# A change to a kernel

A Trainium2 kernel in Tile for eight cores. Each change is traced through the code before it is run; then its result is given, and at the end why.

## The inputs

From the reference program:

~~~python
D_MODEL = 2048
BATCH = 1
SEQ = 512
DEPTH = 1
NSA_HEADS = 8
NSA_KV_GROUPS = 2
NSA_HG = NSA_HEADS // NSA_KV_GROUPS
NSA_DK = 128
NSA_WIDTH = NSA_HEADS * NSA_DK
KV_W = NSA_KV_GROUPS * NSA_DK
CMP_BLOCK = 32
CMP_STRIDE = 16
SEL_BLOCK = 64
SEL_TOPN = 16
WINDOW = 512
Q_BLOCK = 128
FORCE = 1e4
NEG = -1e30
RET_HEADS = 4
RET_DK = 256
RET_DV = 256
RET_WIDTH = RET_HEADS * RET_DV
RET_CHUNK = 128
ROPE_BASE = 10000.0
GN_EPS = 1e-6
MIX_WIDTH = NSA_WIDTH + RET_WIDTH
T5_BUCKETS = 32
T5_MAX_DIST = 128
D_FF = 4 * D_MODEL
NORM_EPS = 1e-6
IN_SIZES = [NSA_WIDTH, 6 * KV_W, 3 * NSA_HEADS, RET_HEADS * RET_DK, RET_HEADS * RET_DK, RET_WIDTH, RET_WIDTH]
D_IN = sum(IN_SIZES)
IN_OFFSETS = np.cumsum(IN_SIZES)[:-1].tolist()
kernel_name = "hymba_nsa_retention_sandwich_block"
_drawn_inputs = setup_float32
def setup_float32(seed: int = 0) -> dict:
    key = jax.random.key(0)
    ks = jax.random.split(key, 20)
    f32 = jnp.float32
    def nrm(k, shape, scale):
        return jax.random.normal(k, shape, f32) * scale
    def gain(k):
        return 1.0 + nrm(k, (DEPTH, D_MODEL), 0.05)
    LDK = CMP_BLOCK * NSA_DK
    return {
        "x": nrm(ks[0], (BATCH, SEQ, D_MODEL), 1.0),
        "norm_mix_pre": gain(ks[1]),
        "w_in": nrm(ks[2], (DEPTH, D_MODEL, D_IN), D_MODEL ** -0.5),
        "cmp_pe_k": nrm(ks[3], (DEPTH, CMP_BLOCK, NSA_DK), 0.1),
        "cmp_w1_k": nrm(ks[4], (DEPTH, LDK, NSA_DK), LDK ** -0.5),
        "cmp_b1_k": nrm(ks[5], (DEPTH, NSA_DK), 0.02),
        "cmp_w2_k": nrm(ks[6], (DEPTH, NSA_DK, NSA_DK), NSA_DK ** -0.5),
        "cmp_pe_v": nrm(ks[7], (DEPTH, CMP_BLOCK, NSA_DK), 0.1),
        "cmp_w1_v": nrm(ks[8], (DEPTH, LDK, NSA_DK), LDK ** -0.5),
        "cmp_b1_v": nrm(ks[9], (DEPTH, NSA_DK), 0.02),
        "cmp_w2_v": nrm(ks[10], (DEPTH, NSA_DK, NSA_DK), NSA_DK ** -0.5),
        "t5_bias": nrm(ks[11], (T5_BUCKETS, NSA_HEADS), 0.2),
        "w_out": nrm(ks[12], (DEPTH, MIX_WIDTH, D_MODEL), MIX_WIDTH ** -0.5),
        "norm_mix_post": gain(ks[13]),
        "norm_mlp_pre": gain(ks[14]),
        "w_up": nrm(ks[15], (DEPTH, D_MODEL, D_FF), D_MODEL ** -0.5),
        "w_down": nrm(ks[16], (DEPTH, D_FF, D_MODEL), D_FF ** -0.5),
        "norm_mlp_post": gain(ks[17]),
    }
def setup_float32(seed=0):
    import zlib
    import numpy as np
    out = dict(_drawn_inputs(seed))
    spreads = {}
    factors = {'cmp_pe_k': 8.0, 'cmp_b1_k': 56.422, 'cmp_b1_v': 7.102}
    for name, (base, spread) in spreads.items():
        noise = np.random.default_rng([zlib.crc32(name.encode()), seed]).standard_normal(out[name].shape)
        drawn = base * np.exp(spread * noise) if base else spread * noise
        out[name] = __import__('jax').numpy.asarray(drawn.astype(out[name].dtype))
    for name, factor in factors.items():
        out[name] = (out[name] * factor).astype(out[name].dtype)
    return out
def setup_inputs():
    return {k: jnp.asarray(v).astype(jnp.bfloat16) for k, v in setup_float32(0).items()}
~~~

## The kernel

This version passes the check below.

~~~python
import math
from contextlib import ExitStack
import numpy as np
import ml_dtypes
import concourse.bass as bass
import concourse.tile as tile
from concourse import mybir
from concourse.replica_groups import get_cc_xor_peer_info
from concourse.kernels.custom_comms.operand import DstId, remote_transfer
BF = mybir.dt.bfloat16
F32 = mybir.dt.float32
AF = mybir.ActivationFunctionType
OP = mybir.AluOpType
AX = mybir.AxisListType
W8 = ("core_a", "core_b", "hbm")
GROUPS = [list(range(8))]
D = 2048
KT = 16
def input_shard_spec():
    return {
        "t5_bias": (None, W8),
        "w_up": (None, None, W8),
        "w_down": (None, W8, None),
    }
def _bf(a):
    return np.ascontiguousarray(np.asarray(a, np.float32).astype(ml_dtypes.bfloat16))
def _consts():
    c = {}
    c["ident"] = _bf(np.eye(128))
    c["anti"] = _bf(np.eye(128)[::-1])
    rel = 511 - np.arange(1024)
    n = np.maximum(rel, 0)
    nf = np.maximum(n, 1).astype(np.float32)
    large = 16 + (np.log(nf / np.float32(16)) / np.float32(np.log(8.0)) * np.float32(16)).astype(np.int32)
    bucket = np.where(n < 16, n, np.minimum(large, 31))
    bucket = np.where(rel < 0, 32, bucket)
    c["onehot"] = _bf(np.arange(33)[:, None] == bucket[None, :])
    f = np.arange(128)
    inv = 10000.0 ** (-2.0 * f / 256.0)
    ang = np.arange(512)[None, :] * inv[:, None]
    c["rope"] = _bf(np.concatenate([np.cos(ang), np.sin(ang)], axis=1))
    lg = np.log(1.0 - np.exp2(-5.0 - np.arange(4)))
    diff = np.arange(512)[None, :] - np.arange(128)[:, None]
    c["decay"] = _bf(np.where(diff[None] >= 0, np.exp(np.maximum(diff, 0)[None] * lg[:, None, None]), 0.0) / 16.0)
    sel = np.zeros((128, 2, 32), np.float32)
    for j in range(2):
        for p in range(128):
            sel[p, j, j * 16 + p % 16] = 1.0
    c["sel"] = _bf(sel.reshape(128, 64))
    c["gsum"] = np.ascontiguousarray((np.arange(128)[:, None] % 16 == np.arange(128)[None, :] % 16).astype(np.float32))
    c["rowok"] = np.ascontiguousarray((np.arange(128) >= 31).astype(np.float32)[:, None])
    return c
def kernel(tc, ins, outs):
    ET = mybir.EngineType
    with tc.manual_schedule(engines={ET.PE, ET.Activation, ET.DVE, ET.Pool, ET.SP}):
        _kernel(tc, ins, outs)
def _kernel(tc, ins, outs):
    nc = tc.nc
    out = outs[0]
    C = _consts()
    T = {k: nc.inline_tensor(v, name="kc_" + k) for k, v in C.items()}
    x = ins["x"]
    w_in = ins["w_in"]
    V = nc.vector
    A = nc.scalar
    G = nc.gpsimd
    MMf = nc.tensor.matmul
    TP = nc.tensor.transpose
    COL = {}
    def open_col(names_dsts):
        cx = tc.collective(replica_groups=GROUPS, shared_outs=[d for _, d in names_dsts], sems=len(names_dsts), stream="main")
        cc = cx.__enter__()
        for i, (n, d) in enumerate(names_dsts):
            COL[n] = (cc, cc.sems[i], d)
        return cx
    def send(name, src, pattern, sizes=None, a2a=False):
        cc, sem, dst = COL[name]
        kw = {"rearrange": pattern} if a2a else {"repeat": pattern, "sizes": sizes}
        inc = cc.remote_dma_broadcast_einops(dst, src, remote_sem=sem, **kw)
        cc.wait_inc(sem, inc, acquire=[dst])
    def send_pair(name, src):
        cc, sem, dst = COL[name]
        for arm in tc.SwitchCoreId([mybir.EngineType.Pool], n=128):
            to = get_cc_xor_peer_info(arm.logical, 1)
            cc.remote_dma(dst, src, remote_sem=sem, pid=to.peer_pid, routing_id=to.peer_routing_id, dma_engine_mask=to.peer_dma_mask)
        cc.wait_inc(sem, 16, acquire=[dst])
    def send_quad(name, src, slots):
        cc, sem, dst = COL[name]
        for arm in tc.SwitchCoreId([mybir.EngineType.Pool], n=128):
            tos = [get_cc_xor_peer_info(arm.logical, i) for i in range(4)]
            cc.remote_dma_fused([remote_transfer(dst_ids=[DstId(rid=to.peer_routing_id, pnc=to.peer_pid) for to in tos], dma_engine_mask=0xFFFF,
                                                 remote_sem=sem.sem, src=src, dsts=[slots[arm.logical % 4]] * 4)])
        cc.wait_inc(sem, 64, acquire=[dst])
    def after(dma, inst):
        tc.add_manual_dep(dma.ins, inst.ins.name, mybir.DependencyInfo(mybir.DependencyClass.Sync, mybir.DependencyReason.DATA), reason="pace the weight loads")
    st = ExitStack()
    with st:
        def pool(name, side=None):
            return tc.sbuf_pool(name=name, bufs=1, side=side, reuse_waits="tile")
        P = st.enter_context(pool("pers"))
        PS = st.enter_context(tc.tile_pool(name="psum", bufs=1, space=bass.MemoryType.PSUM))
        DR = st.enter_context(tc.tile_pool(name="dram", bufs=1, space=bass.MemoryType.DRAM))
        def mm():
            return PS.tile([128, 512], F32, name="mm", tag="mm", bufs=5)
        def trp(shape):
            return PS.tile(shape, BF, name="tr", tag="tr", bufs=2)
        def acc():
            return PS.tile([128, 512], F32, name="acc", tag="acc", bufs=1)
        def cp(eng, o, i):
            if eng is A:
                return A.copy(o, i)
            return eng.tensor_copy(o, i)
        warm = P.tile([128, 512], BF, name="warm")
        V.memset(warm[:], 0.0)
        eps = P.tile([128, 1], F32, name="eps")
        V.memset(eps[:], 1e-6)
        eps2 = P.tile([128, 1], F32, name="eps2")
        A.activation(eps2[:], eps[:], AF.Copy)
        ident = P.tile([128, 128], BF, name="ident")
        anti = P.tile([128, 128], BF, name="anti")
        sel = P.tile([128, 64], BF, name="sel")
        gsum = P.tile([128, 128], F32, name="gsum")
        mhalf = P.tile([128, 4], F32, name="mhalf")
        V.memset(mhalf[:], -0.5)
        wup = [P.tile([128, KT, 256], BF, name=f"wup{f}") for f in range(3)]
        wout = P.tile([128, 2, D], BF, name="wout")
        gains = {n: P.tile([128, 256], BF, name=n) for n in ("norm_mix_post", "norm_mlp_pre", "norm_mlp_post")}
        gpost, gmlp, gfin = gains["norm_mix_post"], gains["norm_mlp_pre"], gains["norm_mlp_post"]
        xs = P.tile([128, 4, 256], BF, name="xs")
        x1 = P.tile([128, 4, 256], F32, name="x1")
        ysc = [P.tile([128, 4, 512], BF, name=f"ysc{i}", tag="y", bufs=4) for i in range(4)]
        rs = [P.tile([128, D], BF, name=f"rs{t}") for t in range(4)]
        xst = ExitStack()
        X = xst.enter_context(pool("xch"))
        rb = X.tile([128, 512], F32, name="rb")
        rst = ExitStack()
        R = rst.enter_context(pool("proj", side="right"))
        xtst = ExitStack()
        XT = xtst.enter_context(pool("xtp"))
        gpre16 = R.tile([16, 128], BF, name="gpre16")
        S = nc.sync
        S.dma_start(out=gpre16[:], in_=ins["norm_mix_pre"][0, :].rearrange("(k p) -> k p", p=128))
        S.dma_start(out=ident[:], in_=T["ident"][:, :])
        xt = XT.tile([128, 4, D], BF, name="xt")
        xo = XT.tile([128, 1024], BF, name="xo")
        for t in range(4):
            S.dma_start(out=xt[:, t, 0:1024], in_=x[0, t * 128:(t + 1) * 128, 0:1024])
        pid = nc.partition_id()
        hd = pid // 2
        par = pid % 2
        qd = pid % 4
        gsl = pid // 4
        W = {n: R.tile([128, KT, 67 if n == "cmp" else (256 if n == "kq" else 128)], BF, name="w_" + n) for n in ("kv", "kq", "vr", "cmp", "qa", "gr")}
        def wsl(off, n):
            return w_in[0, :, bass.ds(off, n)].rearrange("(k p) c -> p k c", p=128)
        rope = ysc[0][:, 0:2, :].rearrange("p a b -> p (a b)")
        onehot = ysc[0][0:33, 2:4, :].rearrange("p a b -> p (a b)")
        w1 = R.tile([64, 32, 128], BF, name="w1")
        peT = R.tile([64, 32], BF, name="peT")
        tbl = R.tile([33, 1], BF, name="tbl")
        V.memset(tbl[32:33, :], -1e30)
        decay = X.tile([128, 512], BF, name="decay")
        rowok = X.tile([128, 1], F32, name="rowok")
        w2 = X.tile([128, 2, 128], BF, name="w2")
        b1 = X.tile([128, 2], BF, name="b1")
        def load_kq(h):
            S.dma_start(out=W["kq"][:, h * 8:h * 8 + 8, :], in_=w_in[0, h * 1024:(h + 1) * 1024, bass.ds(3608 - 1024 * par + hd * 256, 256)].rearrange("(k p) c -> p k c", p=128))
        load_kq(0)
        for t in range(4):
            S.dma_start(out=xt[:, t, 1024:2048], in_=x[0, t * 128:(t + 1) * 128, 1024:2048])
        for h in range(2):
            S.dma_start(out=xo[h * 64:(h + 1) * 64, :], in_=x[0, bass.ds(pid * 64, 64), h * 1024:(h + 1) * 1024])
        load_kq(1)
        S.dma_start(out=tbl[0:32, :], in_=ins["t5_bias"][:, :], allow_slow_non_contiguous=True)
        S.dma_start(out=onehot, in_=T["onehot"][:, :])
        S.dma_start(out=W["vr"][:], in_=wsl(pid * 128 + 4632, 128))
        S.dma_start(out=rope, in_=T["rope"][:, :])
        pe = R.tile([32, 64], BF, name="pe")
        for i, nm in enumerate("kv"):
            S.dma_start(out=pe[:, i * 32:(i + 1) * 32], in_=ins["cmp_pe_" + nm][0][:, bass.ds(qd * 32, 32)])
        load_kv = S.dma_start(out=W["kv"][:], in_=wsl(qd * 256 + gsl * 128 + 1536, 128))
        S.dma_start(out=anti[:], in_=T["anti"][:, :])
        S.dma_start(out=decay[:], in_=T["decay"][bass.ds(hd, 1), :, :].rearrange("o p c -> (o p) c"))
        S.dma_start(out=rowok[:], in_=T["rowok"][:, :])
        for i, nm in enumerate("kv"):
            S.dma_start(out=w2[:, i, :], in_=ins["cmp_w2_" + nm][0])
            S.dma_start(out=b1[:, i:i + 1], in_=ins["cmp_b1_" + nm][0, :].rearrange("(p o) -> p o", o=1), allow_slow_non_contiguous=True)
        identf = R.tile([128, 128], F32, name="identf")
        onesf = R.tile([128, 128], F32, name="onesf")
        gpref = R.tile([128, KT], F32, name="gpref")
        hT = R.tile([128, KT, 512], BF, name="hT")
        rbs = R.tile([128, 64], F32, name="rbs")
        rb3 = rb[:].rearrange("p (r c) -> p r c", r=8)
        xsrc1 = X.tile([128, 512], BF, name="xsrc1")
        xdst1 = X.tile([128, 4, 512], BF, name="xdst1")
        xsrh = X.tile([128, 62], BF, name="xsrh")
        xdsth = X.tile([128, 8, 62], BF, name="xdsth")
        xsrc2 = X.tile([128, 2, 512], BF, name="xsrc2")
        xdst2 = X.tile([128, 8, 1024], BF, name="xdst2")
        vsrc = X.tile([128, 4, 128], BF, name="vsrc")
        mv = X.tile([128, 4, 2], F32, name="mv")
        pst = X.tile([128, 4, 2], F32, name="pst")
        xpeer = xdst2[:, 0, :]
        col = open_col([("rb", rb3), ("kq", xpeer), ("kv", xdst1[:]), ("st", pst[:]), ("h", xdsth[:])])
        for i in range(8):
            wp = mm()
            MMf(wp[:], lhsT=warm[:, 0:128], rhs=warm[:], start=True, stop=True)
        V.memset(onesf[:], 1.0)
        V.tensor_copy(identf[:], ident[:])
        gp0 = trp([128, 16])
        TP(gp0[:], gpre16[:], ident[0:16, 0:16])
        V.tensor_copy(gpref[:], gp0[:])
        ss = R.tile([128, 1], F32, name="ss")
        hsel = R.tile([128, 64], F32, name="hsel")
        V.tensor_tensor(hsel[:], identf[:, 0:64], identf[:, 64:128], OP.add)
        junk = XT.tile([128, 1024], BF, name="junk")
        ms = R.tile([64, 1], F32, name="ms")
        dgo = R.tile([64, 64], F32, name="dgo")
        rstd = R.tile([128, 4], F32, name="rstd")
        def own1():
            g = mm()
            MMf(g[0:64, 0:1], lhsT=hsel[:], rhs=ss[:], start=True, stop=True)
            V.tensor_scalar(ms[:], g[0:64, 0:1], 1.0 / D, 1e-6, OP.mult, OP.add)
            G.tensor_tensor(ms[:], ms[:], mhalf[0:64, 0:1], OP.pow)
        def own2():
            V.tensor_scalar(dgo[:], identf[0:64, 0:64], ms[:], None, OP.mult)
            g = mm()
            MMf(g[:, 0:64], lhsT=onesf[0:64, :], rhs=dgo[:], start=True, stop=True)
            after(load_kv, V.tensor_copy(rbs[:], g[:, 0:64]))
            send("rb", rbs[:], "R p c -> S p R c")
        def xtr(t, h, eng, b0=0, b1=8, bank="tr"):
            pt = PS.tile([128, 8, 128], BF, name="xtr", tag=bank, bufs=2 if bank == "tr" else 5)
            for k in range(b0, b1):
                TP(pt[:, k, :], xt[:, t, (h * 8 + k) * 128:(h * 8 + k + 1) * 128], ident[:])
            z = slice(h * 8 + b0, h * 8 + b1)
            if eng is not A:
                eng.tensor_tensor(hT[:, z, t * 128:(t + 1) * 128], pt[:, b0:b1, :], gpref[:, z].unsqueeze(2).to_broadcast([128, b1 - b0, 128]), OP.mult)
            else:
                for k in range(b0, b1):
                    A.activation(hT[:, h * 8 + k, t * 128:(t + 1) * 128], pt[:, k, :], AF.Copy, scale=gpref[:, h * 8 + k:h * 8 + k + 1])
        def kqp(ps, k0, k1, c0=0):
            for k in range(k0, k1):
                MMf(ps[:], lhsT=W["kq"][:, k, c0:c0 + 128], rhs=hT[:, k, :], start=(k == 0), stop=(k == KT - 1))
        xtr(0, 0, V)
        xtr(1, 0, A, bank="mm")
        xtr(2, 0, V)
        xtr(3, 0, A, 5, 8, bank="mm")
        xtr(3, 0, V, 0, 5, bank="mm")
        ps_k0 = mm()
        ps_k1 = mm()
        kqp(ps_k0, 0, 3)
        xtr(0, 1, A, bank="mm")
        kqp(ps_k0, 3, 5)
        xtr(1, 1, V)
        kqp(ps_k0, 5, 8)
        xtr(2, 1, V)
        xtr(3, 1, V, bank="mm")
        A.activation(junk[:], xo[:], AF.Square, accum_out=ss[:])
        kqp(ps_k1, 0, 8, 128)
        kqp(ps_k0, 8, 10)
        own1()
        kqp(ps_k0, 10, KT)
        own2()
        kqp(ps_k1, 8, KT, 128)
        xtst.close()
        ast = ExitStack()
        E = ast.enter_context(pool("attn"))
        def proj_part(ps, n, k0, k1, c0=0, m=128):
            for k in range(k0, k1):
                MMf(ps[:m, :], lhsT=W[n][:, k, c0:c0 + m], rhs=hT[:, k, :], start=(k == 0), stop=(k == KT - 1))
        wr = R.tile([1, 1024], BF, name="wr")
        for n in range(2):
            wp = mm()
            MMf(wp[0:1, :], lhsT=tbl[:], rhs=onehot[:, n * 512:(n + 1) * 512], start=True, stop=True)
            A.copy(wr[:, n * 512:(n + 1) * 512], wp[0:1, :])
        wrd = DR.tile([1, 1024], BF, name="wrd")
        tt = X.tile([128, 896], BF, name="tt")
        wap = wrd[:]
        A.dma_start(out=wrd[:], in_=wr[:])
        ps_v = mm()
        def vproj(t):
            for k in range(KT):
                MMf(ps_v[:, t * 128:(t + 1) * 128], lhsT=hT[:, k, t * 128:(t + 1) * 128], rhs=W["vr"][:, k, :], start=(k == 0), stop=(k == KT - 1))
        for t in range(4):
            vproj(t)
        dg = E.tile([128, 4, 128], F32, name="dg")
        G.tensor_tensor(dg[:], rb[:].rearrange("p (t c) -> p t c", t=4), identf[:].unsqueeze(1).to_broadcast([128, 4, 128]), OP.mult)
        for t in range(4):
            A.activation(dg[:, t, :], dg[:, t, :], AF.Copy, accum_out=rstd[:, t:t + 1])
        raw = [ysc[3][:, i, :] for i in range(2)]
        t4 = [ysc[2][:, i, :] for i in range(4)]
        cos, sin = rope[:, 0:512], rope[:, 512:1024]
        V.tensor_tensor(raw[0], ps_k0[:], rb[:], OP.mult)
        V.tensor_tensor(t4[0], raw[0], cos, OP.mult)
        V.tensor_tensor(t4[3], raw[0], sin, OP.mult)
        V.tensor_tensor(raw[1], ps_k1[:], rb[:], OP.mult)
        V.tensor_tensor(t4[1], raw[1], sin, OP.mult)
        V.tensor_tensor(xsrc2[:, 0, :], t4[0], t4[1], OP.subtract)
        V.tensor_tensor(t4[2], raw[1], cos, OP.mult)
        last_kq = V.tensor_tensor(xsrc2[:, 1, :], t4[2], t4[3], OP.add)
        kk_ = ysc[1][:, 0:2, :]
        qq_ = ysc[1][:, 2:4, :]
        comb = ysc[1][:].rearrange("p (s a) c -> p s (a c)", s=2)
        A.copy(comb[:, bass.ds(par, 1), :], xsrc2[:].rearrange("p (o a) b -> p o (a b)", o=1))
        send_pair("kq", xsrc2[:].rearrange("p a b -> p (a b)"))
        after(S.dma_start(out=W["cmp"][:, :, 0:32], in_=wsl(pid * 32 + 1024, 32)), last_kq)
        S.dma_start(out=W["cmp"][:, :, 32:64], in_=wsl(pid * 32 + 1280, 32))
        S.dma_start(out=W["cmp"][:, :, 64:67], in_=wsl(pid * 3 + 2560, 3), allow_slow_non_contiguous=True)
        S.dma_start(out=tt[:], in_=bass.AP(tensor=wap.tensor, offset=wap.offset, ap=[[1, 128], [1, 896]]))
        S.dma_start(out=W["qa"][:], in_=wsl(pid * 128, 128))
        for t in range(4):
            last_v = A.activation(vsrc[:, t, :], ps_v[:, t * 128:(t + 1) * 128], AF.Copy, scale=rstd[:, t:t + 1])
        pp = trp([64, 32])
        TP(pp[:], pe[:], ident[0:32, 0:32])
        A.copy(peT[:], pp[:])
        V.tensor_copy(comb[:, bass.ds(1 - par, 1), :], xpeer.unsqueeze(1))
        ps_kv = mm()
        proj_part(ps_kv, "kv", 0, KT)
        last_kv = V.tensor_tensor(xsrc1[:], ps_kv[:], rb[:], OP.mult)
        send_quad("kv", xsrc1[:], [xdst1[:, u, :] for u in range(4)])
        for i, nm in enumerate("kv"):
            dma = S.dma_start(
                out=w1[i * 32:(i + 1) * 32, :, :],
                in_=ins["cmp_w1_" + nm][0].rearrange("(l d) j -> d l j", d=128)[bass.ds(qd * 32, 32), :, :],
            )
            after(dma, last_kv)
        load_gr = [S.dma_start(out=W["gr"][:, h * 8:h * 8 + 8, :], in_=w_in[0, h * 1024:(h + 1) * 1024, bass.ds(pid * 128 + 5656, 128)].rearrange("(k p) c -> p k c", p=128)) for h in range(2)]
        cmpN = E.tile([128, 4, 67], BF, name="cmpN")
        flat = E.tile([64, 32, 31], BF, name="flat")
        def compress():
            pc_ = trp([64, 512])
            for t in range(4):
                TP(pc_[:, t * 128:(t + 1) * 128], cmpN[:, t, 0:64], ident[:])
            c0 = pc_[:, :]
            srcw = bass.AP(tensor=c0.tensor, offset=c0.offset, ap=[list(c0.ap[0]), [1, 32], [16, 31]])
            V.tensor_tensor(flat[:], srcw, peT[:].unsqueeze(2).to_broadcast([64, 32, 31]), OP.add)
        qT = X.tile([128, 512], BF, name="qT")
        gat = X.tile([128, 4, 3], F32, name="gat")
        vg = E.tile([128, 2, 512], BF, name="vg")
        kvg = xdst1
        def gates():
            A.activation(gat[:], cmpN[:, :, 64:67], AF.Tanh, scale=0.5)
            G.tensor_scalar(gat[:], gat[:], 0.5, 0.5, OP.mult, OP.add)
            G.tensor_tensor(gat[:, 0, 0:1], gat[:, 0, 0:1], rowok[:], OP.mult)
        def vtr():
            pt = trp([128, 2, 512])
            for b in range(2):
                for t in range(4):
                    TP(pt[:, b, t * 128:(t + 1) * 128], kvg[:, 2 * b + 1, t * 128:(t + 1) * 128], ident[:])
            A.copy(vg[:, 0, :], pt[:, 0, :])
            V.tensor_copy(vg[:, 1, :], pt[:, 1, :])
        nmx = E.tile([128, 4, 3], F32, name="nmx")
        sm = E.tile([128, 4, 3], F32, name="sm")
        wb = E.tile([128, 4, 3], F32, name="wb")
        PB, PT = {}, {}
        oT = acc()
        oTa = X.tile([128, 512], BF, name="oTa")
        oTr = X.tile([128, 512], BF, name="oTr")
        def qk(t):
            N = 128 * (t + 1)
            PB[t] = E.tile([128, 2, 512], BF, name="pb", tag="pb", bufs=2)
            pss = []
            for b in range(2):
                ps = mm()
                MMf(ps[:, :N], lhsT=qT[:, t * 128:(t + 1) * 128], rhs=kvg[:, 2 * b, 0:N], start=True, stop=False)
                MMf(ps[:, :N], lhsT=anti[:], rhs=tt[:, 384 - 128 * t:512], start=False, stop=True)
                V.tensor_reduce(nmx[:, t, b + 1:b + 2], ps[:, :N], AX.X, OP.max, negate=True)
                A.activation(PB[t][:, b, :N], ps[:, :N], AF.Exp, bias=nmx[:, t, b + 1:b + 2], accum_out=sm[:, t, b + 1:b + 2])
        def scale(t):
            N = 128 * (t + 1)
            V.reciprocal(wb[:, t, 1:3], sm[:, t, 1:3])
            V.tensor_tensor(wb[:, t, 1:3], wb[:, t, 1:3], gat[:, t, 1:3], OP.mult)
            for b in range(2):
                V.tensor_scalar(PB[t][:, b, :N], PB[t][:, b, :N], wb[:, t, b + 1:b + 2], None, OP.mult)
        def trn(t, eng):
            N = 128 * (t + 1)
            PT[t] = E.tile([128, 2, 512], BF, name="pT", tag="pT", bufs=2)
            pt = trp([128, 2, 512])
            for b in range(2):
                for k in range(t + 1):
                    TP(pt[:, b, k * 128:(k + 1) * 128], PB[t][:, b, k * 128:(k + 1) * 128], ident[:])
            cp(eng, PT[t][:, :, :N], pt[:, :, :N])
        def pv(t):
            if t != 1:
                w_ = 256 if t == 0 else 128
                MMf(oT[:, t * 128:t * 128 + w_], lhsT=warm[:, 0:128], rhs=warm[:, 0:w_], start=True, stop=False)
            for b in range(2):
                for k in range(t + 1):
                    MMf(oT[:, t * 128:(t + 1) * 128], lhsT=vg[:, b, k * 128:(k + 1) * 128], rhs=PT[t][:, b, k * 128:(k + 1) * 128], start=False, stop=False)
        hsum = E.tile([128, 62], F32, name="hsum")
        hb = E.tile([128, 62], F32, name="hb")
        h2_ = E.tile([128, 62], F32, name="h2_")
        gl = E.tile([128, 62], BF, name="gl")
        kc = E.tile([128, 31], BF, name="kc")
        vc = E.tile([31, 128], BF, name="vc")
        pc = E.tile([128, 4, 31], F32, name="pc")
        pcb = E.tile([128, 4, 31], BF, name="pcb")
        pTc = E.tile([31, 512], BF, name="pTc")
        def gelu():
            hg = xdsth[:].rearrange("p (g u) c -> p g c u", g=2)
            V.tensor_reduce(hsum[:], hg[:, bass.ds(gsl, 1), :, :].rearrange("p g c u -> p (g c) u"), AX.X, OP.add)
            V.tensor_tensor(hb[:].rearrange("p (i n) -> p i n", i=2), hsum[:].rearrange("p (i n) -> p i n", i=2),
                            b1[:].unsqueeze(2).to_broadcast([128, 2, 31]), OP.add)
            V.tensor_tensor(h2_[:], hb[:], hb[:], OP.mult)
            V.scalar_tensor_tensor(h2_[:], h2_[:], 1.0 / 0.044715, hb[:], OP.add, OP.mult)
        def gelu2():
            A.activation(h2_[:], h2_[:], AF.Tanh, scale=0.044715 * math.sqrt(2.0 / math.pi))
        def gelu3():
            V.scalar_tensor_tensor(gl[:], h2_[:], 1.0, hb[:], OP.add, OP.mult)
        def cmpkv():
            ps = mm()
            MMf(ps[:, 0:31], lhsT=w2[:, 0, :], rhs=gl[:, 0:31], start=True, stop=True)
            A.activation(kc[:], ps[:, 0:31], AF.Copy, scale=0.5)
            ps = mm()
            MMf(ps[0:31, 0:128], lhsT=gl[:, 31:62], rhs=w2[:, 1, :], start=True, stop=True)
            A.activation(vc[:], ps[0:31, 0:128], AF.Copy, scale=0.5)
        def qkc():
            ps = mm()
            for t in range(4):
                o0 = 415 - 128 * t
                MMf(ps[:, 31 * t:31 * t + 31], lhsT=qT[:, t * 128:(t + 1) * 128], rhs=kc[:], start=True, stop=False)
                MMf(ps[:, 31 * t:31 * t + 31], lhsT=anti[:], rhs=tt[:, o0:o0 + 481:16], start=False, stop=True)
            p3 = ps[:, 0:124].rearrange("p (t n) -> p t n", t=4)
            V.tensor_reduce(nmx[:, :, 0], p3, AX.X, OP.max)
            V.tensor_tensor(pc[:], p3, nmx[:, :, 0:1].to_broadcast([128, 4, 31]), OP.subtract)
            A.activation(pc[:], pc[:], AF.Exp)
        def qkc2():
            V.tensor_reduce(sm[:, :, 0], pc[:], AX.X, OP.add)
            V.reciprocal(wb[:, :, 0], sm[:, :, 0])
            V.tensor_tensor(wb[:, :, 0], wb[:, :, 0], gat[:, :, 0], OP.mult)
            V.tensor_tensor(pcb[:], pc[:], wb[:, :, 0:1].to_broadcast([128, 4, 31]), OP.mult)
        def trnc():
            pt = trp([31, 512])
            for t in range(4):
                TP(pt[:, t * 128:(t + 1) * 128], pcb[:, t, :], ident[:])
            A.copy(pTc[:], pt[:])
        def pvc(t, eng):
            z = slice(0, 256) if t == 1 else slice(t * 128, (t + 1) * 128)
            MMf(oT[:, z], lhsT=vc[:], rhs=pTc[:, z], start=False, stop=True)
            cp(eng, oTa[:, z], oT[:, z])
        sT = [E.tile([128, 512 - 128 * m], BF, name=f"sT{m}") for m in range(4)]
        def rscore(m):
            n = 512 - 128 * m
            ps = mm()
            for f in range(2):
                MMf(ps[:, :n], lhsT=kk_[:, f, m * 128:(m + 1) * 128], rhs=qq_[:, f, m * 128:512], start=(f == 0), stop=(f == 1))
            V.tensor_tensor(sT[m][:], ps[:, :n], decay[:, :n], OP.mult)
        ORB = {}
        rr = E.tile([128, 4], F32, name="rr")
        nb = E.tile([128, 4], F32, name="nb")
        ms2 = E.tile([128, 4, 2], F32, name="ms2")
        ro = E.tile([128, 512], F32, name="ro")
        def rout():
            rp = mm()
            for t in range(4):
                z = slice(t * 128, (t + 1) * 128)
                for m in range(t + 1):
                    MMf(rp[:, z], lhsT=sT[m][:, (t - m) * 128:(t - m + 1) * 128], rhs=vsrc[:, m, :], start=(m == 0), stop=(m == t))
            for t in range(4):
                bst = E.tile([128, 6], F32, name="bst", tag="bst", bufs=4)
                V.bn_stats(bst[:], rp[:, t * 128:(t + 1) * 128])
                V.bn_aggr(mv[:, t, :], bst[:])
            A.copy(ro[:], rp[:])
            send_pair("st", mv[:])
        def rrstd():
            V.tensor_tensor(ms2[:], mv[:], pst[:], OP.add)
            V.tensor_tensor(nb[:], mv[:, :, 0], pst[:, :, 0], OP.subtract)
            V.tensor_tensor(nb[:], nb[:], nb[:], OP.mult)
            V.tensor_scalar(nb[:], nb[:], 0.25, 1e-6, OP.mult, OP.add)
            V.scalar_tensor_tensor(rr[:], ms2[:, :, 1], 0.5, nb[:], OP.mult, OP.add)
            G.tensor_tensor(rr[:], rr[:], mhalf[:, 0:4], OP.pow)
        def rrstd2():
            G.tensor_tensor(nb[:], ms2[:, :, 0], rr[:], OP.mult)
            G.tensor_scalar(nb[:], nb[:], -0.5, None, OP.mult)
        def orb(t):
            ORB[t] = E.tile([128, 128], BF, name="orb", tag="orb", bufs=4)
            G.tensor_scalar(ORB[t][:], ro[:, t * 128:(t + 1) * 128], rr[:, t:t + 1], nb[:, t:t + 1], OP.mult, OP.add)
        def rtr(t):
            pt = trp([128, 128])
            TP(pt[:], ORB[t][:], ident[:])
            V.scalar_tensor_tensor(oTr[:, t * 128:(t + 1) * 128], pt[:], 0.5, sg[:, t * 128:(t + 1) * 128], OP.mult, OP.mult)
        def wo(t):
            for n in range(4):
                last = wop(t, n)
            return last
        def wmm(t, n):
            ps = mm()
            MMf(ps[:], lhsT=oTa[:, t * 128:(t + 1) * 128], rhs=wout[:, 0, n * 512:(n + 1) * 512], start=True, stop=False)
            MMf(ps[:], lhsT=oTr[:, t * 128:(t + 1) * 128], rhs=wout[:, 1, n * 512:(n + 1) * 512], start=False, stop=True)
            return ps
        def wev(t, n, ps, eng):
            last = cp(eng, y[t][:, n * 512:(n + 1) * 512], ps[:])
            if n == 3:
                send(f"rs{t}", y[t][:], "R (S a) c -> S (R a) c", a2a=True)
            return last
        def wop(t, n, eng=None):
            return wev(t, n, wmm(t, n), eng or (A, V)[n % 2])
        N1 = {}
        def spin(n):
            ps = mm()
            for i in range(n):
                MMf(ps[:], lhsT=warm[:, 0:128], rhs=warm[:], start=True, stop=True)
        def rsum(t):
            ps = mm()
            for q in range(4):
                for e in range(2):
                    MMf(ps[q * 32:(q + 1) * 32, 0:256], lhsT=sel[:, e * 32:(e + 1) * 32],
                        rhs=rs[t][:, (2 * q + e) * 256:(2 * q + e + 1) * 256], start=(e == 0), stop=(e == 1), tile_position=(0, q * 32))
            return ps
        def sq(i, src):
            jk = P.tile([128, 256], BF, name="jk", tag="jk", bufs=1)
            s2 = P.tile([128, 1], F32, name="s2", tag="s2", bufs=4)
            A.activation(jk[:], src, AF.Square, accum_out=s2[:])
            return s2
        def rms_of(s2):
            g = mm()
            MMf(g[:, 0:1], lhsT=gsum[:], rhs=s2[:], start=True, stop=True)
            r = P.tile([128, 1], F32, name="r", tag="r", bufs=4)
            A.activation(r[:], g[:, 0:1], AF.Sqrt, bias=eps[:], scale=1.0 / D)
            return r
        def c1a(t):
            ps = rsum(t)
            tmp = P.tile([128, 256], F32, name="tmp", tag="tmp", bufs=4)
            V.tensor_tensor(tmp[:], ps[:, 0:256], gpost[:], OP.mult)
            s2 = sq(0, ps[:, 0:256])
            N1[t] = (s2, tmp)
        def c1b1(t):
            s2, tmp = N1[t]
            N1[t] = (rms_of(s2), tmp)
        def c1b(t):
            c1b1(t)
            c1b2(t)
        def c1b2(t):
            r, tmp = N1[t]
            V.reciprocal(r[:], r[:])
            V.scalar_tensor_tensor(x1[:, t, :], tmp[:], r[:], xs[:, t, :], OP.mult, OP.add)
            s2 = sq(1, x1[:, t, :])
            V.tensor_tensor(tmp[:], x1[:, t, :], gmlp[:], OP.mult)
            N1[t] = (s2, tmp)
        def c1c(t):
            s2, tmp = N1[t]
            r = rms_of(s2)
            V.reciprocal(r[:], r[:])
            h2 = P.tile([128, 256], BF, name="h2", tag="h2", bufs=4)
            N1["h2", t] = V.tensor_scalar(h2[:], tmp[:], r[:], None, OP.mult)
            send(f"ag{t}", h2[:], "R (q a) c -> S (R a) q c", {"a": 16})
        def hid():
            for i in range(2):
                hp = mm()
                for l in range(32):
                    MMf(hp[:, 0:31], lhsT=w1[i * 32:(i + 1) * 32, l, :], rhs=flat[i * 32:(i + 1) * 32, l, :], start=(l == 0), stop=(l == 31))
                hl = A.copy(xsrh[:, 31 * i:31 * i + 31], hp[:, 0:31])
            after(load_gr[1], hl)
            send("h", xsrh[:], "R p c -> S p R c")
        rscore(0)
        rscore(1)
        ps_c = mm()
        for t in range(4):
            for k in range(KT):
                MMf(ps_c[:, t * 67:(t + 1) * 67], lhsT=hT[:, k, t * 128:(t + 1) * 128], rhs=W["cmp"][:, k, :], start=(k == 0), stop=(k == KT - 1))
        V.tensor_tensor(cmpN[:], ps_c[:, 0:268].rearrange("p (t c) -> p t c", t=4), rstd[:].unsqueeze(2).to_broadcast([128, 4, 67]), OP.mult)
        rscore(2)
        rscore(3)
        ps_q = mm()
        proj_part(ps_q, "qa", 0, 8)
        compress()
        rout()
        proj_part(ps_q, "qa", 8, 11)
        hid()
        proj_part(ps_q, "qa", 11, KT)
        V.scalar_tensor_tensor(qT[:], ps_q[:], 128 ** -0.5, rb[:], OP.mult, OP.mult)
        gates()
        col.__exit__(None, None, None)
        h2flat = xdst2[:].rearrange("p r c -> p (r c)")
        H2A = [h2flat[:, t * 2048:(t + 1) * 2048].rearrange("p (q c) -> p q c", c=256) for t in range(4)]
        col = open_col([(f"rs{t}", rs[t][:]) for t in range(4)] + [(f"ag{t}", H2A[t]) for t in range(4)])
        vtr()
        qk(0)
        gelu()
        gelu2()
        qk(1)
        gelu3()
        rrstd()
        rrstd2()
        for t in range(4):
            orb(t)
        ps_g = mm()
        proj_part(ps_g, "gr", 0, 8)
        scale(0)
        cmpkv()
        proj_part(ps_g, "gr", 8, 12)
        trn(0, A)
        scale(1)
        qkc()
        proj_part(ps_g, "gr", 12, KT)
        gg = ysc[3][:, 2:4, :].rearrange("p a b -> p (a b)").bitcast(F32)
        V.tensor_tensor(gg, ps_g[:], rb[:], OP.mult)
        trn(1, A)
        qkc2()
        th = ysc[0][:, 2:4, :].rearrange("p a b -> p (a b)").bitcast(F32)
        A.activation(th, gg, AF.Tanh, scale=0.5)
        pv(0)
        pv(1)
        trnc()
        sg = X.tile([128, 512], BF, name="sg")
        V.scalar_tensor_tensor(sg[:], th, 1.0, gg, OP.add, OP.mult)
        pvc(1, A)
        rtr(0)
        rtr(1)
        qk(2)
        for i in range(2):
            S.dma_start(out=wout[:, i, :], in_=ins["w_out"][0, bass.ds(pid * 128 + 1024 * i, 128), :])
        rst.close()
        wst = ExitStack()
        WR = wst.enter_context(pool("wlate", side="right"))
        wup.append(WR.tile([128, KT, 256], BF, name="wup3"))
        wdn = WR.tile([128, 8, D], BF, name="wdn")
        def load_up(f):
            r = []
            for kh in range(2):
                r.append(S.dma_start(out=wup[f][:, kh * 8:kh * 8 + 8, :], in_=ins["w_up"][0, kh * 1024:(kh + 1) * 1024, f * 256:(f + 1) * 256].rearrange("(k p) c -> p k c", p=128)))
            return r
        def load_dn(f):
            return S.dma_start(out=wdn[:, f, :], in_=ins["w_down"][0, f * 128:(f + 1) * 128, :])
        load_up(0)
        S.dma_start(out=sel[:], in_=T["sel"][:, :])
        S.dma_start(out=gsum[:], in_=T["gsum"][:, :])
        for n, tl in gains.items():
            gap = ins[n][:, :]
            S.dma_start(out=tl[:], in_=bass.AP(tensor=gap.tensor, offset=gap.offset, ap=[[256, 8], [0, 16], [1, 256]]))
        for q in range(8):
            S.dma_start(out=xs[q * 16:(q + 1) * 16, :, :],
                        in_=x[0].rearrange("(t s a) c -> s a t c", t=4, a=16)[bass.ds(pid, 1), :, :, q * 256:(q + 1) * 256].rearrange("o a t c -> (o a) t c"))
        y = [P.tile([128, D], BF, name=f"y{t}", tag="y", bufs=4) for t in range(4)]
        wo(0)
        scale(2)
        wop(1, 0)
        wop(1, 1)
        trn(2, A)
        wop(1, 2)
        y1last = wop(1, 3)
        for dma in load_up(1):
            after(dma, y1last)
        pv(2)
        pvc(2, A)
        rtr(2)
        qk(3)
        wop(2, 0, V)
        wop(2, 1, V)
        c1a(0)
        A.activation(eps2[:], sm[:, 3, 2:3], AF.Sqrt)
        ps22 = wmm(2, 2)
        ps23 = wmm(2, 3)
        c1b1(0)
        scale(3)
        wev(2, 2, ps22, A)
        wev(2, 3, ps23, V)
        c1a(1)
        c1b2(0)
        trn(3, V)
        spin(4)
        c1b(1)
        spin(3)
        c1c(0)
        pv(3)
        c1c(1)
        for dma in load_up(2):
            after(dma, N1["h2", 1])
        pvc(3, A)
        rtr(3)
        wop(3, 0)
        wop(3, 1)
        ast.close()
        lst = ExitStack()
        L = lst.enter_context(pool("late"))
        wop(3, 2)
        wop(3, 3)
        h2T = [L.tile([128, KT, 256], BF, name=f"h2T{h}") for h in range(2)]
        def h2tr(t, engs):
            h, j = t // 2, t % 2
            for g2 in range(2):
                pt = trp([128, 8, 128])
                for kk in range(8):
                    k = g2 * 8 + kk
                    TP(pt[:, kk, :], H2A[t][:, k // 2, (k % 2) * 128:(k % 2 + 1) * 128], ident[:])
                r = cp(engs[g2], h2T[h][:, g2 * 8:g2 * 8 + 8, j * 128:(j + 1) * 128], pt[:])
            return r
        h2tr(0, (V, A))
        lasth = h2tr(1, (V, A))
        for dma in load_up(3):
            after(dma, lasth)
        uT = [L.tile([128, 8, 256], BF, name=f"uT{h}") for h in range(2)]
        def up(h, f):
            ps = mm()
            for k in range(KT):
                MMf(ps[:, 0:256], lhsT=wup[f // 2][:, k, (f % 2) * 128:(f % 2 + 1) * 128], rhs=h2T[h][:, k, :], start=(k == 0), stop=(k == KT - 1))
            rl = L.tile([128, 256], F32, name="rl", tag="rl", bufs=2)
            a = A.activation(rl[:], ps[:, 0:256], AF.Relu)
            V.tensor_tensor(uT[h][:, f, :], rl[:], ps[:, 0:256], OP.mult)
            if h == 0:
                after(load_dn(f), a)
        def down(t, n):
            h, j = t // 2, t % 2
            ps = mm()
            for f in range(8):
                MMf(ps[:], lhsT=uT[h][:, f, j * 128:(j + 1) * 128], rhs=wdn[:, f, n * 512:(n + 1) * 512], start=(f == 0), stop=(f == 7))
            if t == 3 and n == 3:
                cp(A, y[t][:, 1536:1792], ps[:, 0:256])
                cp(V, y[t][:, 1792:2048], ps[:, 256:512])
                send("rs3b", y[t][:, 1536:2048], "R (S a) c -> S (R a) c", a2a=True)
                return
            cp((A, V)[n % 2], y[t][:, n * 512:(n + 1) * 512], ps[:])
            if t == 3 and n == 2:
                send("rs3", y[t][:, 0:1536], "R (S a) c -> S (R a) c", a2a=True)
            elif n == 3:
                send(f"rs{t}", y[t][:], "R (S a) c -> S (R a) c", a2a=True)
        def c2a(t):
            ps = rsum(t)
            tmp = P.tile([128, 256], F32, name="tmp", tag="tmp", bufs=4)
            if t == 3:
                s2 = sq(0, ps[:, 0:256])
            V.tensor_tensor(tmp[:], ps[:, 0:256], gfin[:], OP.mult)
            if t < 3:
                s2 = sq(0, ps[:, 0:256])
            N1[t] = (s2, tmp)
        def c2b(t):
            s2, tmp = N1[t]
            r = rms_of(s2)
            V.reciprocal(r[:], r[:])
            fo = P.tile([128, 256], BF, name="fo", tag="h2", bufs=4)
            V.scalar_tensor_tensor(fo[:], tmp[:], r[:], x1[:, t, :], OP.mult, OP.add)
            rows = out[0, t * 128:(t + 1) * 128, :].rearrange("p (q c) -> p q c", c=256)
            if t < 3:
                send(f"ag{t}", fo[:], "R (q a) c -> S (R a) q c", {"a": 16})
                S.dma_start(out=rows, in_=H2A[t])
            else:
                send("ag3", fo[0:64, :], "R (q a) c -> S (R a) q c", {"a": 16})
                send("ag3b", fo[64:128, :], "R (q a) c -> S (R a) q c", {"a": 16})
                S.dma_start(out=rows[:, 0:4, :], in_=H2A[t][:, 0:4, :])
                A.dma_start(out=rows[:, 4:8, :], in_=H2A[t][:, 4:8, :])
        up(0, 0)
        up(0, 1)
        c1a(2)
        up(0, 2)
        c1a(3)
        c1b(2)
        up(0, 3)
        c1b(3)
        c1c(2)
        up(0, 4)
        c1c(3)
        up(0, 5)
        up(0, 6)
        up(0, 7)
        h2tr(2, (V, A))
        h2tr(3, (V, A))
        col.__exit__(None, None, None)
        col = open_col([(f"rs{t}", rs[t][:]) for t in range(3)] + [("rs3", rs[3][:, 0:1536]), ("rs3b", rs[3][:, 1536:2048])]
                       + [(f"ag{t}", H2A[t]) for t in range(3)] + [("ag3", H2A[3][:, 0:4, :]), ("ag3b", H2A[3][:, 4:8, :])])
        for f in range(8):
            up(1, f)
        for n in range(4):
            down(0, n)
        for n in range(4):
            down(1, n)
            if n == 1:
                c2a(0)
            if n == 2:
                c2b(0)
        for n in range(4):
            down(2, n)
            if n == 1:
                c2a(1)
            if n == 2:
                c2b(1)
        for n in range(4):
            down(3, n)
            if n == 1:
                c2a(2)
            if n == 2:
                c2b(2)
        c2a(3)
        c2b(3)
        col.__exit__(None, None, None)
        wst.close()
        lst.close()
        xst.close()
~~~

## The check

Each version is built for the chip and then run in the instruction-level simulator with its race detector on. The run must end, and the outputs must be finite and agree with the reference within bounds. A version can fail by a data race, a semaphore race, a deadlock, NaN or inf, wrong values, a read of memory that it has not written, or a refusal by the build. The simulator fills memory that was never written with NaN and refuses most reads of bytes that still belong to an earlier tile. Tile gives a tile its slot at its first write; tiles of one tag take their slots in the order in which the code first writes them, while other ready work may be reordered; a deadlock over slots is found when the kernel is built.

## Change 1, to the kernel above

~~~diff
--- before.py
+++ after.py
@@ -47,7 +47,7 @@
         for p in range(128):
             sel[p, j, j * 16 + p % 16] = 1.0
     c["sel"] = _bf(sel.reshape(128, 64))
-    c["gsum"] = np.ascontiguousarray((np.arange(128)[:, None] % 16 == np.arange(128)[None, :] % 16).astype(np.float32))
+    c["gsum"] = np.ascontiguousarray((np.arange(128)[:, None] % 16 == np.arange(128)[None, :] % 16).astype(np.float32) / D)
     c["rowok"] = np.ascontiguousarray((np.arange(128) >= 31).astype(np.float32)[:, None])
     return c
 def kernel(tc, ins, outs):
@@ -512,11 +512,15 @@
             s2 = P.tile([128, 1], F32, name="s2", tag="s2", bufs=4)
             A.activation(jk[:], src, AF.Square, accum_out=s2[:])
             return s2
-        def rms_of(s2):
+        def rms_of(s2, eng):
             g = mm()
             MMf(g[:, 0:1], lhsT=gsum[:], rhs=s2[:], start=True, stop=True)
             r = P.tile([128, 1], F32, name="r", tag="r", bufs=4)
-            A.activation(r[:], g[:, 0:1], AF.Sqrt, bias=eps[:], scale=1.0 / D)
+            if eng is A:
+                A.activation(r[:], g[:, 0:1], AF.Sqrt, bias=eps[:])
+            else:
+                V.tensor_scalar(r[:], g[:, 0:1], 1e-6, None, OP.add)
+                G.tensor_tensor(r[:], r[:], mhalf[:, 0:1], OP.pow)
             return r
         def c1a(t):
             ps = rsum(t)
@@ -524,26 +528,30 @@
             V.tensor_tensor(tmp[:], ps[:, 0:256], gpost[:], OP.mult)
             s2 = sq(0, ps[:, 0:256])
             N1[t] = (s2, tmp)
-        def c1b1(t):
+        def c1b1(t, eng=A):
             s2, tmp = N1[t]
-            N1[t] = (rms_of(s2), tmp)
-        def c1b(t):
-            c1b1(t)
-            c1b2(t)
-        def c1b2(t):
+            N1[t] = (rms_of(s2, eng), tmp)
+        def c1b2(t, eng=A):
             r, tmp = N1[t]
-            V.reciprocal(r[:], r[:])
+            if eng is A:
+                V.reciprocal(r[:], r[:])
             V.scalar_tensor_tensor(x1[:, t, :], tmp[:], r[:], xs[:, t, :], OP.mult, OP.add)
             s2 = sq(1, x1[:, t, :])
             V.tensor_tensor(tmp[:], x1[:, t, :], gmlp[:], OP.mult)
             N1[t] = (s2, tmp)
-        def c1c(t):
-            s2, tmp = N1[t]
-            r = rms_of(s2)
-            V.reciprocal(r[:], r[:])
+        def c1b(t):
+            c1b1(t)
+            c1b2(t)
+        def c1c2(t, eng=A):
+            r, tmp = N1[t]
+            if eng is A:
+                V.reciprocal(r[:], r[:])
             h2 = P.tile([128, 256], BF, name="h2", tag="h2", bufs=4)
             N1["h2", t] = V.tensor_scalar(h2[:], tmp[:], r[:], None, OP.mult)
             send(f"ag{t}", h2[:], "R (q a) c -> S (R a) q c", {"a": 16})
+        def c1c(t):
+            c1b1(t)
+            c1c2(t)
         def hid():
             for i in range(2):
                 hp = mm()
@@ -589,25 +597,24 @@
         scale(0)
         cmpkv()
         proj_part(ps_g, "gr", 8, 12)
+        qkc()
+        scale(1)
         trn(0, A)
-        scale(1)
-        qkc()
         proj_part(ps_g, "gr", 12, KT)
+        trn(1, A)
+        qkc2()
+        pv(0)
+        trnc()
         gg = ysc[3][:, 2:4, :].rearrange("p a b -> p (a b)").bitcast(F32)
         V.tensor_tensor(gg, ps_g[:], rb[:], OP.mult)
-        trn(1, A)
-        qkc2()
         th = ysc[0][:, 2:4, :].rearrange("p a b -> p (a b)").bitcast(F32)
         A.activation(th, gg, AF.Tanh, scale=0.5)
-        pv(0)
         pv(1)
-        trnc()
         sg = X.tile([128, 512], BF, name="sg")
         V.scalar_tensor_tensor(sg[:], th, 1.0, gg, OP.add, OP.mult)
         pvc(1, A)
         rtr(0)
         rtr(1)
-        qk(2)
         for i in range(2):
             S.dma_start(out=wout[:, i, :], in_=ins["w_out"][0, bass.ds(pid * 128 + 1024 * i, 128), :])
         rst.close()
@@ -633,48 +640,41 @@
                         in_=x[0].rearrange("(t s a) c -> s a t c", t=4, a=16)[bass.ds(pid, 1), :, :, q * 256:(q + 1) * 256].rearrange("o a t c -> (o a) t c"))
         y = [P.tile([128, D], BF, name=f"y{t}", tag="y", bufs=4) for t in range(4)]
         wo(0)
-        scale(2)
-        wop(1, 0)
-        wop(1, 1)
-        trn(2, A)
-        wop(1, 2)
-        y1last = wop(1, 3)
+        y1last = wo(1)
         for dma in load_up(1):
             after(dma, y1last)
+        qk(2)
+        c1a(0)
+        scale(2)
+        c1b1(0, G)
+        trn(2, A)
         pv(2)
         pvc(2, A)
         rtr(2)
+        c1b2(0, G)
+        wop(2, 0)
+        wop(2, 1)
+        c1a(1)
+        c1b1(0, G)
         qk(3)
-        wop(2, 0, V)
-        wop(2, 1, V)
-        c1a(0)
-        A.activation(eps2[:], sm[:, 3, 2:3], AF.Sqrt)
-        ps22 = wmm(2, 2)
-        ps23 = wmm(2, 3)
-        c1b1(0)
+        wop(2, 2)
+        wop(2, 3)
+        c1b1(1, G)
+        c1c2(0, G)
+        c1b2(1, G)
         scale(3)
-        wev(2, 2, ps22, A)
-        wev(2, 3, ps23, V)
-        c1a(1)
-        c1b2(0)
-        trn(3, V)
-        spin(4)
-        c1b(1)
-        spin(3)
-        c1c(0)
+        trn(3, A)
+        c1b1(1, G)
         pv(3)
-        c1c(1)
+        pvc(3, A)
+        rtr(3)
+        c1c2(1, G)
         for dma in load_up(2):
             after(dma, N1["h2", 1])
-        pvc(3, A)
-        rtr(3)
-        wop(3, 0)
-        wop(3, 1)
+        wo(3)
         ast.close()
         lst = ExitStack()
         L = lst.enter_context(pool("late"))
-        wop(3, 2)
-        wop(3, 3)
         h2T = [L.tile([128, KT, 256], BF, name=f"h2T{h}") for h in range(2)]
         def h2tr(t, engs):
             h, j = t // 2, t % 2
@@ -685,20 +685,26 @@
                     TP(pt[:, kk, :], H2A[t][:, k // 2, (k % 2) * 128:(k % 2 + 1) * 128], ident[:])
                 r = cp(engs[g2], h2T[h][:, g2 * 8:g2 * 8 + 8, j * 128:(j + 1) * 128], pt[:])
             return r
+        uT = [L.tile([128, 8, 256], BF, name=f"uT{h}") for h in range(2)]
+        def up(h, f, c0=0, c1=256):
+            ps = mm()
+            z = slice(c0, c1)
+            for k in range(KT):
+                MMf(ps[:, z], lhsT=wup[f // 2][:, k, (f % 2) * 128:(f % 2 + 1) * 128], rhs=h2T[h][:, k, z], start=(k == 0), stop=(k == KT - 1))
+            rl = L.tile([128, 256], F32, name="rl", tag="rl", bufs=2)
+            a = A.activation(rl[:, z], ps[:, z], AF.Relu)
+            V.tensor_tensor(uT[h][:, f, z], rl[:, z], ps[:, z], OP.mult)
+            if h == 0 and c1 == 256:
+                after(load_dn(f), a)
         h2tr(0, (V, A))
+        A.activation(eps2[:], sm[:, 3, 2:3], AF.Sqrt)
+        for f in range(3):
+            up(0, f, 0, 128)
         lasth = h2tr(1, (V, A))
         for dma in load_up(3):
             after(dma, lasth)
-        uT = [L.tile([128, 8, 256], BF, name=f"uT{h}") for h in range(2)]
-        def up(h, f):
-            ps = mm()
-            for k in range(KT):
-                MMf(ps[:, 0:256], lhsT=wup[f // 2][:, k, (f % 2) * 128:(f % 2 + 1) * 128], rhs=h2T[h][:, k, :], start=(k == 0), stop=(k == KT - 1))
-            rl = L.tile([128, 256], F32, name="rl", tag="rl", bufs=2)
-            a = A.activation(rl[:], ps[:, 0:256], AF.Relu)
-            V.tensor_tensor(uT[h][:, f, :], rl[:], ps[:, 0:256], OP.mult)
-            if h == 0:
-                after(load_dn(f), a)
+        for f in range(3):
+            up(0, f, 128, 256)
         def down(t, n):
             h, j = t // 2, t % 2
             ps = mm()
@@ -725,7 +731,7 @@
             N1[t] = (s2, tmp)
         def c2b(t):
             s2, tmp = N1[t]
-            r = rms_of(s2)
+            r = rms_of(s2, A)
             V.reciprocal(r[:], r[:])
             fo = P.tile([128, 256], BF, name="fo", tag="h2", bufs=4)
             V.scalar_tensor_tensor(fo[:], tmp[:], r[:], x1[:, t, :], OP.mult, OP.add)
@@ -738,10 +744,7 @@
                 send("ag3b", fo[64:128, :], "R (q a) c -> S (R a) q c", {"a": 16})
                 S.dma_start(out=rows[:, 0:4, :], in_=H2A[t][:, 0:4, :])
                 A.dma_start(out=rows[:, 4:8, :], in_=H2A[t][:, 4:8, :])
-        up(0, 0)
-        up(0, 1)
         c1a(2)
-        up(0, 2)
         c1a(3)
         c1b(2)
         up(0, 3)
~~~

### Trace

1. Hunks in the diff's order.
- `gsum` constant divided by `D`; F32 [128,128].
- `rms_of(s2, eng)`: an `A` Sqrt path without `scale`, and a V add plus G pow path. Tags "mm" and "r".
- `c1b1`, `c1b2`, `c1c2`, `c1b`, `c1c` regrouped. `N1` and tags "s2", "tmp", "h2".
- Attention block reordered: `qkc`, `scale(1)`, `trn(0)`, `trn(1)`, `qkc2`, `pv(0)`, `trnc`. Tags "tr", "pT", "mm" and bank `acc`.
- `qk(2)` moved past `rst.close()`. Middle block reordered, `spin` calls dropped, all of `wo(3)` put before `ast.close()`.
- `up` gains `c0, c1`; f = 0..2 run as column halves around `h2tr(1, ...)`. The line `A.activation(eps2[:], sm[:, 3, 2:3], AF.Sqrt)` moves from the middle block to after `h2tr(0, (V, A))`.
- `c2b` passes `A`. `up(0,0)`, `up(0,1)`, `up(0,2)` removed from the later sequence.

2. Does the division change values? 1/2048 is a power of two, exact in F32. `gsum` is used only in `rms_of`. The A path computes sqrt(g + eps), as before. The G path computes (g + 1e-6)^-0.5, and `c1b2` and `c1c2` skip the reciprocal unless `eng is A`. `c2b` passes `A` and keeps its reciprocal. Values agree.

3. Are the operands legal? `V.tensor_scalar(r[:], g[:, 0:1], 1e-6, None, OP.add)` reads PSUM on VectorE, with one PSUM input. `G.tensor_tensor(r[:], r[:], mhalf[:, 0:1], OP.pow)` touches only SBUF, and the Trainium skill (GPSIMD reference) forbids that engine only PSUM here. `mhalf` is [128,4], filled by `V.memset` at the start. Closed.

4. Does `N1` hold what each call unpacks?
- t=0: `c1a(0)` gives (s2,tmp); `c1b1(0,G)` gives (r,tmp); `c1b2(0,G)` gives (s2,tmp); the second `c1b1(0,G)` gives (r,tmp); `c1c2(0,G)` consumes it.
- t=1: `c1a`, `c1b1`, `c1b2`, `c1b1`, `c1c2`, the same.
- t=2,3: `c1b` is `c1b1` then `c1b2`, and `c1c` is `c1b1` then `c1c2`, all with A.

The `eng` arguments match at each pair. "tmp" has four first-stage tiles in four slots, and c2a(0) reuses the first after c1c2(0). Closed.

5. Does the attention reorder form a cycle?
- PE: cmpkv, gr 8..12, qkc, trn(0), gr 12..16, trn(1), pv(0), trnc, pv(1), pvc(1), rtr(0), rtr(1).
- V: scale(0), qkc reduce and subtract, scale(1), qkc2, gg, sg.
- A: kc, vc, qkc exp, both trn copies, pTc copy, th, oTa copy.

`qkc` needs `kc`, earlier on A. `trn(1)` needs `scale(1)`, earlier on V and itself free of A's later work. `trnc` needs qkc2, ahead of gg. `th` needs gg, `sg` needs th, and rtr needs sg. Every edge points backward. `ps_g` lives across two cmpkv tiles and one qkc tile: four of five "mm" slots. Closed.

6. Does oT still accumulate? `pv(0)` starts over columns 0:256 with zeros and `pv(1)` adds, then `pvc(1)` finishes 0:256. `trnc` writes a "tr" bank, so it cannot clear bits in `acc`. The start of `pv(2)` clears the bank's bits only after the earlier groups are complete, and pv(3) follows pvc(2). Closed.

7. Does `qk(2)` after `rst.close()` read a closed pool? It reads `qT`, `kvg` and `tt` in X, `anti` in P, and writes PB, `nmx`, `sm` in E. None is in R. PB[2] takes the slot of PB[0], last read by trn(0). PT[2] follows pv(0), and PT[3] follows pv(1). Closed.

8. Middle block, Pool order: rs0, rs1, pow(0), pow(0), rs2, pow(1), ag0, pow(1), ag1, rs3. Each pow waits on V's add, PE's `gsum` matmul and A's square, all issued earlier in code. Sends keep the order rs0, rs1, rs2, ag0, ag1, rs3 on all cores. The SP wait `after(dma, N1["h2", 1])` sits before `load_up(3)`; nothing up to `c1c2(1)` needs `wup[2]`. Closed.

9. The split `up`: columns 0:128 of h2T[0] are written by `h2tr(0)` (j=0), columns 128:256 by `h2tr(1)` (j=1). `up(0,f,0,128)` for f=0,1,2 reads `wup[0]` and `wup[1]`, loaded before load_up(3). The second half covers the rest of `uT[0][:, f]`. `load_dn(f)` fires only when `c1 == 256`: f=0..2 there, f=3..7 in the later calls. All eight load once. Closed.

10. The moved Sqrt: who owns `sm`? `sm = E.tile([128, 4, 3], F32, name="sm")`, and E is `ast.enter_context(pool("attn"))`. The new order is `wo(3)`, `ast.close()`, `L = lst.enter_context(pool("late"))`, h2T and uT, `h2tr(0, (V, A))`, then the read of `sm[:, 3, 2:3]`. So a tile of a closed pool is read after a new pool has opened on the same side. Before the change this read stood ahead of the close.

11. Do L's tiles take those bytes? E and L both open on the default side on top of X. If E is laid out as declared, dg is 0..2048, cmpN (4·67·2 = 536) ends at 2584, flat (1984) at 4568, vg (2048) at 6616, nmx at 6664, and sm is about 6664..6712. h2T[0] is 16·256·2 = 8192 bytes from the same base and covers `sm`. Laid out by first write, dg, the sT tiles, ro and vg come ahead, so `sm` lies above 11 KiB, beyond h2T[0] and under later L tiles.

12. What follows for h2T[0]? A tile's release depends on all its accessors, so `sm` is released only after the moved activation. `h2tr(0, (V, A))` makes V copy groups 0..7 and A copy groups 8..15 into h2T[0]. With reuse of `sm`'s bytes, both need that release. A's copy precedes the Sqrt in A's program order under `manual_schedule`, and ScalarE's queue is strict FIFO by the Trainium skill (TensorE page). A's copy waits for the release, the release waits for the Sqrt, and the Sqrt stands behind the copy: a cycle.

13. If the release were instead fixed at the close, the read would hit bytes already given to h2T[0], a stale-tile read. If `sm` fell under tiles first written later, the read could survive, since `up` follows it. The printed code does not show which layout the builder takes.

14. Weighing: arithmetic, `N1`, slots, PSUM and the split `up` all close. The one fault is the read of `sm` after `ast.close()`, with L's first tile written ahead of it on the same engine. The release rule makes that a slot cycle in the declared layout, likely found at build. A read of another tile's bytes is the second possibility, and a refusal of a closed tile the third. The forecast is a deadlock.

Verdict before the run: it deadlocks (chance of passing: 12 in 100).

### Result

The version deadlocked.

~~~text
concourse.bass_interp.DeadlockException: Deadlock detected!
Core 0, ins I-1520, BassTilePoolBoundary (release boundary of pool attn) from kernel.py::675 deadlocked waiting for instruction I-1548, InstActivation from kernel.py::700 to complete in instruction I-1520
Core 0, ins I-1520, BassTilePoolBoundary (release boundary of pool attn) from kernel.py::675 deadlocked waiting for instruction I-2443, BassTileRelease from test.py::544 to start in instruction I-1520
Core 0, ins I-1521, BassTilePoolBoundary (alloc boundary of pool late) from kernel.py::677 deadlocked waiting for instruction I-1520, BassTilePoolBoundary (release boundary of pool attn) from kernel.py::675 to start in instruction I-1521
Core 0, ins I-1537, InstTensorCopy from kernel.py::112 deadlocked waiting for instruction I-1521, BassTilePoolBoundary (alloc boundary of pool late) from kernel.py::677 to complete in instruction I-1537
Core 0, ins I-1547, InstTensorCopy from kernel.py::111 deadlocked waiting for instruction I-1521, BassTilePoolBoundary (alloc boundary of pool late) from kernel.py::677 to complete in instruction I-1547
Core 0, ins I-1548, InstActivation from kernel.py::700 deadlocked waiting for instruction I-1547, InstTensorCopy from kernel.py::111 to start in instruction I-1548
Core 0, ins I-1550, InstMatmult from kernel.py::693 deadlocked waiting for instruction I-1537, InstTensorCopy from kernel.py::112 to complete in instruction I-1550
Core 0, ins I-1550, InstMatmult from kernel.py::693 deadlocked waiting for instruction I-1521, BassTilePoolBoundary (alloc boundary of pool late) from kernel.py::677 to complete in instruction I-1550
Core 0, ins I-1551, InstMatmult from kernel.py::693 deadlocked wa
~~~

## Trying a fix

Steps 10 and 12 found this. I-1520 is `attn`'s release boundary, I-1521 `late`'s allocation boundary, I-1547 the ScalarE copy into `h2T[0]`, I-1548 the Sqrt at line 700 reading `sm`. The boundaries close the cycle whatever the layout. The Sqrt needs a live input; `eps` is persistent.

~~~diff
--- before.py
+++ after.py
@@ -698,5 +698,5 @@
                 after(load_dn(f), a)
         h2tr(0, (V, A))
-        A.activation(eps2[:], sm[:, 3, 2:3], AF.Sqrt)
+        A.activation(eps2[:], eps[:], AF.Sqrt)
         for f in range(3):
             up(0, f, 0, 128)
~~~

The Sqrt no longer accesses a tile of `attn`, so that pool's release needs only instructions ahead of the boundary. `eps` is 1e-6 in a [128, 1] tile of `P`, open to the end, and nothing reads `eps2`, so no value changes and no space is added. No other printed line after `ast.close()` names an E tile. The risk left is a race or a wrong value among the reordered middle block and split `up` calls, which the deadlock could hide. Chance of passing: 89 in 100.

The patched version passed the check.

The pass confirms that reading `eps[:]` removes the cycle, and that the split `up` calls and reordered middle block hide no second fault that the check sees; the patched version was not run on a chip. For the check the patch cures the fault. It keeps the Sqrt's place and the rest of the change, and gives up only the read of `sm`. Moving the old line above `ast.close()` was another place to mend, untested.

## Why change 1 failed

The deciding rule comes from the message, which names no byte ranges: a closed pool's release boundary waits for an accessor of its tiles even where that accessor stands after the close, and the allocation boundary of the next pool that lies on its bytes, here `late`, waits for that release. In the passing kernel the read of `sm` stood after `qk(3)` and before `ast.close()`, so ScalarE reached it ahead of any copy into `h2T[0]`.

On a chip. The build stops while the instructions are being ordered, so no program exists and nothing reaches a chip.

The trace in hindsight. Steps 10 and 12 decided it, and both hold in the order they give: a read after the close, behind a ScalarE copy into the new pool.

Step 13 is false in "If `sm` fell under tiles first written later, the read could survive": the copies wait for the allocation boundary of the whole "late" pool, so the position of `sm` does not matter.

Step 14 is too narrow in "a slot cycle in the declared layout", as is the condition "With reuse of `sm`'s bytes" in step 12: the printed cycle runs through pool boundaries. The sums of step 11 in declared order recount correctly without padding. For the layout by first write, the four kinds of tile that it names come to 8704 bytes, and `sm` lies above 11 KiB only with others counted too, such as `cmpN`, `flat` and the `bst` tiles. Neither sum decides anything, and the message does not show the layout.

The patched version passed, which bears out steps 2 to 9 as far as the check goes.

To carry over. When an instruction is moved past a pool's close, check that every tile it reads or writes belongs to a pool still open. If the next pool's allocation boundary waits for the closed pool's release, the two boundaries close a cycle wherever the instruction must come after an access to the next pool, be it by the order of its own in-order engine, as here, or by a dependency.
